# A change to a kernel

A Trainium2 kernel in raw Bass. Each change is traced through the code before it is run; then its result is given, and at the end why.

## The inputs

From the reference program:

~~~python
D_MODEL = 1024
BATCH = 1
SEQ = 512
DEPTH = 2
HEAD_DIM = 64
A_HEADS = 8
A_KV_HEADS = 2
B_HEADS = 8
B_KV_HEADS = 2
IDX_HEADS = 8
IDX_DIM = 64
WINDOW = 128
BLOCK = 128
TOPK_MAX = 256
ROPE_THETA = 10000.0
D_FF = ((-(-8 * D_MODEL // 3)) + 255) // 256 * 256
ALPHA = (2.0 * DEPTH) ** 0.25
BETA = (8.0 * DEPTH) ** -0.25
A_Q = A_HEADS * HEAD_DIM
A_KV = A_KV_HEADS * HEAD_DIM
B_Q = B_HEADS * HEAD_DIM
B_KV = B_KV_HEADS * HEAD_DIM
I_Q = IDX_HEADS * IDX_DIM
I_K = IDX_DIM
I_W = IDX_HEADS
_PIECES = [A_Q, A_KV, A_KV, B_Q, B_KV, B_KV, I_Q, I_K]
SPLITS = [int(v) for v in np.cumsum(_PIECES)]
D_IN = SPLITS[-1] + I_W
kernel_name = "hybrid_swa_sink_dsa_deepnorm_adaln"
_drawn_inputs = setup_inputs
def setup_inputs(seed: int = 0) -> dict:
    key = jax.random.key(seed)
    ks = jax.random.split(key, 20)
    f32 = jnp.float32
    nrm = lambda k, shape, s: jax.random.normal(k, shape, f32) * s
    x = nrm(ks[0], (BATCH, SEQ, D_MODEL), 1.0)
    c = nrm(ks[1], (BATCH, D_MODEL), 1.0)
    offset = jax.random.randint(ks[2], (BATCH, 1), 0, 1024, dtype=jnp.int32)
    positions = offset + jnp.arange(SEQ, dtype=jnp.int32)[None, :]
    w_ada = nrm(ks[3], (DEPTH, D_MODEL, 6 * D_MODEL), 0.5 * D_MODEL ** -0.5)
    b_ada = nrm(ks[4], (DEPTH, 6 * D_MODEL), 0.01)
    col_scale = np.ones((D_IN,), np.float32)
    col_scale[SPLITS[1]:SPLITS[2]] = BETA
    col_scale[SPLITS[4]:SPLITS[5]] = BETA
    w_in = nrm(ks[5], (DEPTH, D_MODEL, D_IN), D_MODEL ** -0.5) * jnp.asarray(col_scale)
    attn_sinks = nrm(ks[6], (DEPTH, A_HEADS), 1.0)
    g_a = 1.0 + nrm(ks[7], (DEPTH, A_Q), 0.02)
    g_b = 1.0 + nrm(ks[8], (DEPTH, B_Q), 0.02)
    w_o = nrm(ks[9], (DEPTH, A_Q + B_Q, D_MODEL), BETA * (A_Q + B_Q) ** -0.5)
    ln1_g = 1.0 + nrm(ks[10], (DEPTH, D_MODEL), 0.02)
    ln1_b = nrm(ks[11], (DEPTH, D_MODEL), 0.02)
    w_gate = nrm(ks[12], (DEPTH, D_MODEL, D_FF), D_MODEL ** -0.5)
    w_up = nrm(ks[13], (DEPTH, D_MODEL, D_FF), D_MODEL ** -0.5)
    w_down = nrm(ks[14], (DEPTH, D_FF, D_MODEL), BETA * D_FF ** -0.5)
    ln2_g = 1.0 + nrm(ks[15], (DEPTH, D_MODEL), 0.02)
    ln2_b = nrm(ks[16], (DEPTH, D_MODEL), 0.02)
    return {"x": x, "c": c, "positions": positions, "w_ada": w_ada, "b_ada": b_ada,
            "w_in": w_in, "attn_sinks": attn_sinks, "g_a": g_a, "g_b": g_b, "w_o": w_o,
            "ln1_g": ln1_g, "ln1_b": ln1_b, "w_gate": w_gate, "w_up": w_up, "w_down": w_down,
            "ln2_g": ln2_g, "ln2_b": ln2_b}
def setup_inputs(seed=0):
    import zlib
    import numpy as np
    out = dict(_drawn_inputs(seed))
    spreads = {}
    factors = {'attn_sinks': 4.013, 'g_a': 6.032, 'g_b': 5.72}
    for name, (base, spread) in spreads.items():
        noise = np.random.default_rng([zlib.crc32(name.encode()), seed]).standard_normal(out[name].shape)
        drawn = base * np.exp(spread * noise) if base else spread * noise
        out[name] = __import__('jax').numpy.asarray(drawn.astype(out[name].dtype))
    for name, factor in factors.items():
        out[name] = (out[name] * factor).astype(out[name].dtype)
    return out
~~~

## The kernel

This version passes the check below. Parts that the changes do not touch are left out, as marked.

~~~python
from contextlib import ExitStack
import numpy as np
import concourse.bass as bass
from concourse import mybir
F32 = mybir.dt.float32
F32R = mybir.dt.float32r
I32 = mybir.dt.int32
ALU = mybir.AluOpType
ACT = mybir.ActivationFunctionType
P = 128
D_MODEL, SEQ, DEPTH = 1024, 512, 2
HD = 64
HEADS = 8
# ... lines 14 to 20 left out
T = SEQ // P
KD = D_MODEL // P
HALF = D_MODEL // 2
FC = D_FF // P
FG = (12, FC - 12)
PW = 1024
CW = (512, 328, 512, 256, 512)
CK = (2, 2, 2, 4, 2)
CP = tuple(KD // k for k in CK)
C0P = tuple(sum(CP[:c]) for c in range(5))
WO_P = sum(CP)
GU_P = (WO_P + 8, WO_P + 8 + 2 * FG[0] + FG[0])
DN_P = (GU_P[0] + 2 * FG[0], GU_P[1] + 2 * FG[1])
NP = DN_P[1] + FG[1]
RING = 4
assert NP % RING == 0 and NP == 92 and D_MODEL == 1024 and SEQ == 512
PHASES = [(C0P[c], CP[c]) for c in range(5)] + [(WO_P, 4), (WO_P + 4, 4)]
# ... lines 38 to 43 left out
IDX_TILES = (3, 2, 1)
WO0_ORDER = (0, 3, 1, 2)
SC_AT = (None, 0, 256, 640)
SC_W = 1152
# ... lines 48 to 70 left out
ROUND_TILES = {i: [t for t in IDX_TILES if i in ROUNDS_AT[t]] for i in range(64)}
MASKS_AT = {36: (1,), 41: (3,), 54: (2,)}
SH1, SC1, SH2, SC2, GT1, GT2 = range(6)
# ... lines 74 to 83 stand in the diff
CUT = -3.1e38
NEG = -1.0e38
def keys_of(unit):
# ... lines 87 to 89 left out
def build_trunk(nc, x, c_col, positions, inv_freq, weights, w_ada, b_ada, b_gate, ln_col, ln_row, sinks, g_col, out):
    with ExitStack() as ctx:
        def sb(name, shape, dt=F32, on=ctx):
            return on.enter_context(nc.sbuf_tensor(name, shape, dt))
        def sem(name):
            return ctx.enter_context(nc.semaphore(name))
        bank = [ctx.enter_context(nc.psum_tensor(f"bank{i}", [P, 512], F32)) for i in range(8)]
        w_raw = sb("w_raw", [P, RING, PW])
        w_hi = sb("w_hi", [P, RING, PW], F32R)
        w_lo = sb("w_lo", [P, RING, PW], F32R)
        xs = sb("xs", [P, T, D_MODEL])
        hT_hi = sb("hT_hi", [P, KD, SEQ], F32R)
        hT_lo = sb("hT_lo", [P, KD, SEQ], F32R)
        scratch = sb("scratch", [P, PW])
        ada_w = sb("ada_w", [P, RING, PW])
        ada_acc = sb("ada_acc", [P, 2, PW])
# ... lines 106 to 108 left out
        ident = sb("ident", [P, P])
# ... lines 110 to 113 left out
        cc = sb("cc", [P, 2, KD])
        modb = sb("modb", [P, 6 * DEPTH, KD])
        mod = sb("mod", [P, 6 * DEPTH, KD])
        lnc = sb("lnc", [P, 2 * DEPTH, 2, KD])
        hcoef = sb("hcoef", [P, 2 * DEPTH, 2, KD])
        gcol = sb("gcol", [P, DEPTH, 2, 4])
        nsink = sb("nsink", [P, DEPTH, HEADS])
# ... lines 121 to 133 left out
        with ExitStack() as att:
# ... lines 135 to 142 left out
            scores = sb("scores", [P, SC_W], on=att)
# ... lines 144 to 146 left out
        angles = pq[:, 1, 0:2]
        queries = qT[:].rearrange("p a b s -> p (a b s)")
        keys = kT[:].rearrange("p a b s -> p (a b s)")
        first_ada = [ada_w[:, n, :] for n in range(RING)]
# ... lines 151 to 154 left out
        first_ada += [pk[:].rearrange("p t n -> p (t n)"), g_row[:]]
        with ExitStack() as ffn:
            gu_hi = sb("gu_hi", [P, FG[0], SEQ], F32R, on=ffn)
            gu_lo = sb("gu_lo", [P, FG[0], SEQ], F32R, on=ffn)
            silu_g = sb("silu_g", [P, 2, SEQ], on=ffn)
            gu = sb("gu", [P, 2, SEQ], on=ffn)
# ... lines 161 to 167 stand in the diff
        pos_in = sem("pos_in")
        row_in = sem("row_in")
        c_in = sem("c_in")
# ... lines 171 to 174 left out
        hi_ready = sem("hi_ready")
        lo_ready = sem("lo_ready")
        piece_used = sem("piece_used")
# ... lines 178 to 180 left out
        h_scaled_dve = sem("h_scaled_dve")
        h_scaled_act = sem("h_scaled_act")
        h_hi = sem("h_hi")
        h_lo = sem("h_lo")
# ... lines 185 to 222 left out
        gu_lo_ready = sem("gu_lo_ready")
        ada_used = sem("ada_used")
        ada_half = sem("ada_half")
# ... lines 226 to 231 stand in the diff
        late_coef = sem("late_coef")
        late_transposed = sem("late_transposed")
        late_scaled_dve = sem("late_scaled_dve")
        late_scaled_act = sem("late_scaled_act")
        late_hi = sem("late_hi")
        late_lo = sem("late_lo")
# ... lines 238 to 242 left out
        rope_angle = sem("rope_angle")
        rope_table = sem("rope_table")
        def mod_column(g, k, n):
# ... lines 246 to 253 stand in the diff
            return g % 2 if g < 5 else int(g not in (9, 11))
        def converted(l, p):
            return l * NP + p + 1
# ... lines 257 to 266 left out
        def wait_phase(eng, l, q, t):
            if place(q, t) < T - 1:
                eng.wait_ge(tile_done, l * 33 + 3 * q + place(q, t) + 1)
            else:
                eng.wait_ge(piece_used, used(l, PHASES[q][0] + PHASES[q][1] - 1))
        def dve_chunks(stage, t):
            return 0 if stage > 0 and t < 2 else 4
        def scaled_dve(stage, t):
            return t + 1 if stage == 0 else T + 2 * (stage - 1) + max(t - 1, 0)
        def h_part(stage, t):
            return gt_row if stage == 0 and t % 2 else scratch
# ... lines 278 to 282 left out
        def at_tile(stage, t):
            return T * stage + t + 1
# ... lines 285 to 339 left out
        def _(sp):
            for n in range(2 * KD):
                sp.dma_start(first_ada[n][:, 0:EARLY], w_ada[n // KD, n % KD][:, 0:EARLY])\
                    .then_inc(ada_first_in[n], 16)
            def load_x(t):
# ... lines 345 to 360 stand in the diff
                    sp.wait_ge(lo_ready, i * RING + (s - RING + 1))
                    sp.dma_start(w_raw[:, s, :], weights[i * RING + s]).then_inc(raw_in[s], 16)
            for t in range(T):
                for half in range(2):
                    sp.wait_ge(out_ready, 2 * t + half + 1)
                    cols = slice(half * HALF, (half + 1) * HALF)
                    sp.dma_start(out[t][:, cols], xs[:, t, cols]).then_inc(out_done, 16)
            sp.wait_ge(out_done, 16 * 2 * T)
        @block.gpsimd
        def _(pool):
            fetched = [2 * KD]
            def ada_fetch(upto):
                while fetched[0] < upto:
# ... lines 374 to 377 left out
                    pool.dma_start(ada_w[:, n % RING, :], w_ada[n // KD, n % KD]).then_inc(ada_in[n % RING], 16)
# ... lines 379 to 423 left out
            def ln_rows(stage):
                if stage > 1:
                    pool.wait_ge(affine_done, at_tile(stage - 2, T - 1))
# ... lines 427 to 429 left out
            nc.gpsimd.memset(ident[:], 0.0).then_inc(pool_step, 1)
# ... lines 431 to 439 left out
            summed = 0
            for part, cols in enumerate((slice(0, EARLY), LATE)):
# ... lines 442 to 448 stand in the diff
                                                first_ada[n if i else first][:, cols], ALU.add)\
                            .then_inc(ada_summed, 1)
# ... lines 451 to 507 left out
        def _(pe):
# ... lines 509 to 516 left out
            def transpose_x(stage, t, b0):
# ... lines 518 to 520 left out
                else:
                    pe.wait_ge(xhat_ready, at_tile(stage - 1, t))
                if t >= 2:
                    pe.wait_ge(h_scaled_dve, scaled_dve(stage, t - 2))
                    pe.wait_ge(h_scaled_act, at_tile(stage, t - 2))
# ... lines 526 to 529 left out
            def reduce_mod(g, b):
                pe.wait_ge(ada_used, (g + 1) * KD)
                for k in range(KD):
                    m = pe.matmul(bank[b][:, k:k + 1], ada_acc[:, g % 2, k * P:(k + 1) * P], ones[:, 0:1],
                                  start=True, stop=True)
# ... lines 535 to 559 stand in the diff
                                          start=not vector and g == 0 and k == KE, stop=vector,
                                          skip_group_check=True)
                        if vector:
                            m.then_inc(mod_reduced, 1)
            def early_transpose(t):
                pe.wait_ge(x_in[t], 16)
                pe.wait_ge(consts, 4)
                if t == 1:
                    pe.wait_ge(early_taken, 2)
                if t >= 2:
# ... lines 570 to 584 stand in the diff
                    pe.matmul(bank[7][:, 0:2 * P], ident[:], band[:], start=True, stop=True)
            def spread_gate(l, which, b):
                g = ADA_ORDER.index((l, (GT1, GT2)[which]))
                pe.wait_ge(ada_used, (g + 1) * KD)
                for half in range(2):
                    m = pe.matmul(bank[b + half][:], ones[:], ada_acc[:, acc_of(g), half * 512:(half + 1) * 512],
                                  start=True, stop=True)
                m.then_inc(gt_spread, 1)
            def fresh_piece(dst, l, p, a_hi, a_lo, rows, k0, nk, width, first, last):
                s = slot(l, p)
                pe.wait_ge(hi_ready, converted(l, p))
# ... lines 596 to 599 left out
                pe.wait_ge(lo_ready, converted(l, p))
# ... lines 601 to 605 left out
            def accumulate(l, q, j0, j1, a_hi, a_lo, nk, width, wait_tile, wait_rows=None):
                p0, n = PHASES[q]
# ... lines 608 to 628 left out
            def finish_tile(l, q, t, a_hi, a_lo, wait_tile):
                p0, n = PHASES[q]
# ... lines 631 to 648 left out
            def project_first(l):
                p0, n = PHASES[0]
                def block(t, j):
# ... lines 652 to 665 left out
                    if t == T - 1:
                        m.then_inc(piece_used, 1)
# ... lines 668 to 675 left out
            def open_first():
                p0, n = PHASES[0]
                def product(t, k, a, w, first=False, last=False):
                    at = (k % CK[0]) * CW[0]
                    return pe.matmul(bank[BANKS[0] + t][:], a[:, k, t * P:(t + 1) * P],
                                     w[:, slot(0, p0 + k // CK[0]), at:at + CW[0]], start=first, stop=last)
                def pairs(t, j, a, w):
# ... lines 683 to 740 stand in the diff
                    else:
                        if l == 0:
# ... lines 743 to 745 left out
                accumulate(l, c, j0, j1, hT_hi, hT_lo, CK[c], CW[c], wait_tile)
            def finish_queries(l, t):
                p0, n = PHASES[2]
                rows = slice(t * P, (t + 1) * P)
                for j in range(2, n):
                    if t == 0:
                        wait_piece(l, p0 + j)
# ... lines 753 to 758 left out
                    if t == T - 1:
                        m.then_inc(piece_used, 1)
# ... lines 761 to 906 left out
            def out_first(l, t):
                p0, n = PHASES[WO0]
# ... lines 909 to 951 left out
            def gate_up(l, g):
# ... lines 953 to 982 left out
                def product(j, cols):
                    s = (s0 + j) % RING
                    for k in range(KD):
                        w = slice(k * P, (k + 1) * P)
                        m = split_product(bank[b0 + j][:, cols], w_hi[:, s, w], w_lo[:, s, w],
                                          hT_hi[:, k, cols], hT_lo[:, k, cols], k == 0, k == KD - 1)
                    return m
# ... lines 990 to 1013 left out
            def down(l, g, half):
                q = DN00 + 2 * g + half
                last = (g, half) == (1, 1)
# ... lines 1017 to 1019 left out
                def wait_tile(t):
# ... lines 1021 to 1024 left out
                    elif q == DN00 and t == T - 1:
                        pe.wait_ge(mod_taken, ADA_COLUMNS)
# ... lines 1027 to 1041 left out
                for t in range(T):
                    finish_tile(l, q, t, gu_hi, gu_lo, wait_tile)
                    if l + 1 < DEPTH and t > 0:
# ... lines 1045 to 1057 stand in the diff
                if l == 0:
                    open_first()
                else:
# ... lines 1061 to 1113 left out
        def _(act):
            conv = [0]
            def convert(l, upto):
                while conv[0] < min(l * NP + upto, DEPTH * NP):
                    p = conv[0]
                    if WO_P <= p % NP < WO_P + 8:
                        act.wait_ge(weight_gained, 8 * l + p % NP - WO_P + 1)
                    else:
                        act.wait_ge(raw_in[p % RING], 16 * (p // RING + 1))
                    act.wait_ge(piece_used, p + 1)
                    nc.scalar.activation(w_hi[:, p % RING, :], w_raw[:, p % RING, :], ACT.Copy).then_inc(hi_ready, 1)
                    conv[0] += 1
            def build_h(stage, t, b0, upto):
# ... lines 1127 to 1134 left out
                for k in range(dve_chunks(stage, t), KD):
                    m = nc.scalar.activation(h_part(stage, t)[:, k * P:(k + 1) * P],
                                             bank[b0 + 2 * (t % 2) + k // 4][:, (k % 4) * P:(k % 4 + 1) * P],
                                             ACT.Identity, scale=hcoef[:, stage, 0, k:k + 1],
                                             bias=hcoef[:, stage, 1, k:k + 1])
# ... lines 1140 to 1146 left out
            def evacuate(l, c, t):
# ... lines 1148 to 1155 left out
                elif c == 1:
# ... lines 1157 to 1163 left out
                    nc.scalar.activation(wi[:, t, :], src[:, HD + 2 * P:HD + 2 * P + HEADS], ACT.Copy,
                                         scale=HEADS ** -0.5 * HD ** -0.5).then_inc(proj_evac, 1)
# ... lines 1166 to 1185 left out
            def relu(l, i, h):
                act.wait_ge(idx_scored, 24 * l + 8 * i + h + 1)
                part = index_bank(h)[:, 0:(IDX_TILES[i] + 1) * P]
# ... lines 1189 to 1242 left out
            def feed(l, g):
                p0 = GU_P[g]
                f0 = gu_before(l, g)
                s0 = slot(l, p0)
                with act.Fori(0, FG[g] // 2) as i:
                    for f in range(2):
                        act.wait_ge(piece_used, i * 4 + used(l, p0 + 2 * f))
                        nc.scalar.activation(silu_g[:, f, :], bank[GU_BANK[g] + 2 * f][:], ACT.Silu)\
                            .then_inc(gate_read, 1)
                        for j in (2 * f + 4, 2 * f + 5):
                            s = (s0 + j) % RING
                            act.wait_ge(raw_in[s], i * 16 + 16 * ((l * NP + p0 + j) // RING + 1))
                            act.wait_ge(piece_used, i * 4 + (l * NP + p0 + j + 1))
                            nc.scalar.activation(w_hi[:, s, :], w_raw[:, s, :], ACT.Copy).then_inc(hi_ready, 1)
                        act.wait_ge(gu_ready, i * 2 + (f0 + f + 1 + 2))
                        nc.scalar.activation(gu_hi[:, bass.ds(i * 2 + f, 1), :], gu[:, f:f + 1, :], ACT.Copy)\
                            .then_inc(gu_hi_ready, 1)
                conv[0] += 4 * (FG[g] // 2)
            def build_early(t, upto):
# ... lines 1262 to 1270 stand in the diff
                act.wait_ge(h_scaled_act, at_tile(0, t))
                act.wait_ge(h_scaled_dve, scaled_dve(0, t))
                nc.scalar.activation(hT_hi[:, 0:KE, t * P:(t + 1) * P],
# ... lines 1274 to 1293 stand in the diff
            act.dma_start(angles[:, 0, 32:36].bitcast(I32), positions).then_inc(pos_in, 16)
            for dst, src in ((modb[:], b_ada), (lnc[:], ln_col), (gcol[:], g_col)):
                act.dma_start(dst, src).then_inc(small_in, 16)
            act.dma_start(nsink[:], sinks.to_broadcast([P, DEPTH, HEADS])).then_inc(small_in, 16)
            act.wait_ge(c_in, 16)
            nc.scalar.activation(cc[:, 1, :], cc[:, 0, :], ACT.Silu).then_inc(rope_table, 1)
            nc.scalar.sem_inc(gate_read, 2)
            act.wait_ge(rope_table, 1)
            for n in SUM_FIRST[0] + SUM_FIRST[1]:
# ... lines 1303 to 1320 stand in the diff
                        convert(l, C0P[2] + 2)
                    for t in range(T):
# ... lines 1323 to 1372 left out
        def _(dve):
# ... lines 1374 to 1376 left out
            def step(ins):
                steps[0] += 1
                ins.then_inc(dve_step, 1)
                dve.wait_ge(dve_step, steps[0])
            def convert(l, upto):
                while conv[0] < min(l * NP + upto, DEPTH * NP):
                    p = conv[0]
                    dve.wait_ge(hi_ready, p + 1)
                    if WO_P + 4 <= p % NP < WO_P + 8:
                        dve.wait_ge(weight_gained, 8 * l + p % NP - WO_P + 1)
                        dve.wait_ge(lo_ready, p)
                    nc.vector.tensor_tensor(w_lo[:, p % RING, :], w_raw[:, p % RING, :],
                                            w_hi[:, p % RING, :].bitcast(F32), ALU.subtract).then_inc(lo_ready, 1)
                    conv[0] += 1
# ... lines 1391 to 1394 left out
                        dve.wait_ge(ada_used, n)
                    ada_piece(n, k, g)
# ... lines 1397 to 1433 stand in the diff
                    .then_inc(early_taken, 1)
                dve.wait_ge(early_taken, 2)
# ... lines 1436 to 1444 stand in the diff
                                               in1=lnc[:, 0, 0, ks], op0=ALU.add, op1=ALU.mult)
                step(nc.vector.scalar_tensor_tensor(out=hcoef[:, 0, 1, ks], in0=mod[:, 1, ks], scalar=1.0,
                                                    in1=lnc[:, 0, 1, ks], op0=ALU.add, op1=ALU.mult))
                nc.vector.tensor_tensor(hcoef[:, 0, 1, ks], hcoef[:, 0, 1, ks], mod[:, 0, ks], ALU.add)\
                    .then_inc(ready, 1)
                dve.wait_ge(ready, 1)
# ... lines 1451 to 1457 stand in the diff
                m.then_inc(h_scaled_dve, 1)
            def split_early(t):
                dve.wait_ge(h_hi, at_tile(0, t))
                cols = slice(t * P, (t + 1) * P)
# ... lines 1462 to 1477 stand in the diff
                if k == 0:
                    if g == 11:
# ... lines 1480 to 1484 left out
                else:
                    nc.vector.scalar_tensor_tensor(out=acc, in0=ada_w[:, n % RING, :], scalar=cc[:, 1, k:k + 1],
                                                   in1=acc, op0=ALU.mult, op1=ALU.add).then_inc(ada_used, 1)
            def take_mod(g, b):
# ... lines 1489 to 1496 left out
                m.then_inc(mod_taken, 1)
# ... lines 1498 to 1548 left out
            def add_index_head(l, i, h):
# ... lines 1550 to 1553 left out
                part = index_bank(h)[:, 0:w]
# ... lines 1555 to 1714 left out
            def affine(stage, t):
                dve.wait_ge(row_in, 32 * stage)
                dve.wait_ge(x_transposed, at_tile(stage, t))
                step(nc.vector.tensor_tensor(xs[:, t, :], xs[:, t, :], g_row[:], ALU.mult))
                nc.vector.tensor_tensor(xs[:, t, :], xs[:, t, :], b_row[:], ALU.add).then_inc(affine_done, 1)
                dve.wait_ge(affine_done, at_tile(stage - 1, t))
            def rope_tables():
                two_pi = 2.0 * np.pi
                c1 = np.float32(np.round(two_pi * 2 ** 8) / 2 ** 8)
                c2 = np.float32(np.round((two_pi - float(c1)) * 2 ** 20) / 2 ** 20)
                c3 = np.float32(two_pi - float(c1) - float(c2))
                magic = 1.5 * 2 ** 23
                pos_f = top8[:, 0, 0:T]
                step(nc.vector.tensor_copy(pos_f, angles[:, 0, 32:36].bitcast(I32)))
                ang = angles[:, 0, 64:192]
                for t in range(T):
# ... lines 1731 to 1737 stand in the diff
                step(nc.vector.tensor_scalar(turns, turns, -magic, None, ALU.add))
                r = angles[:, 1, 0:256]
                for i in range(2):
                    m = nc.vector.scalar_tensor_tensor(out=r[:, i * 128:(i + 1) * 128],
                                                       in0=turns[:, i * 128:(i + 1) * 128], scalar=-float(c1),
                                                       in1=ang, op0=ALU.mult, op1=ALU.add)
# ... lines 1744 to 1750 stand in the diff
                step(nc.vector.tensor_scalar(r[:, 128:256], r[:, 128:256], float(np.float32(np.pi / 2)), None,
                                             ALU.add))
                pi = float(np.nextafter(np.float32(np.pi), np.float32(0)))
                nc.vector.tensor_scalar(r, r, pi, -pi, ALU.min, ALU.max).then_inc(rope_angle, 1)
            def rope_signs():
                dve.wait_ge(rope_table, 2)
                s = angles[:, 1, 0:128].rearrange("p (t d) -> p t d", t=T)
                c = angles[:, 1, 128:256].rearrange("p (t d) -> p t d", t=T)
                nc.vector.tensor_scalar(sin_t[:, :, 0:32], s, -1.0, None, ALU.mult)
                nc.vector.tensor_copy(sin_t[:, :, 32:64], s)
                nc.vector.tensor_copy(cos_t[:, :, 0:32], c)
                nc.vector.tensor_copy(cos_t[:, :, 32:64], c).then_inc(tables_ready, 1)
                dve.wait_ge(tables_ready, 1)
# ... lines 1764 to 1794 left out
            def feed(l, g):
                p0 = GU_P[g]
# ... lines 1797 to 1816 left out
                for i0, i1 in ((0, 1), (1, 5), (5, 6)) if with_ada else ((0, FG[g] // 2),):
                    with dve.Fori(i0, i1) as i:
                        for f in range(2):
# ... lines 1820 to 1824 left out
                            nc.vector.tensor_tensor(gu[:, f, :], bank[GU_BANK[g] + 2 * f + 1][:], silu_g[:, f, :],
                                                    ALU.mult).then_inc(gu_ready, 1)
                            low_half(i, 2 * f + 5)
                            dve.wait_ge(gu_hi_ready, i * 2 + (f0 + f + 1))
                            at = bass.ds(i * 2 + f, 1)
# ... lines 1830 to 1833 left out
                        if with_ada and i1 == 5:
                            dve.wait_ge(mod_reduced, i + 4)
                            nc.vector.tensor_tensor(mod[:, bass.ds(i + 4, 1), :],
                                                    bank[3][:, 0:KD].unsqueeze(1),
                                                    modb[:, bass.ds(i + 4, 1), :], ALU.add).then_inc(mod_taken, 1)
                if with_ada:
                    dve.wait_ge(mod_taken, ADA_COLUMNS)
                conv[0] += 4 * (FG[g] // 2)
            nc.vector.sem_inc(gu_ready, 2)
            dve.wait_ge(consts, 4)
# ... lines 1844 to 1851 stand in the diff
            first_coefficients(0, KE, coef_ready)
# ... lines 1853 to 1878 stand in the diff
                    convert(l, C0P[1] + 2)
                    for t in range(2, T):
                        rope_direct(t)
                    convert(l, C0P[1] + 3)
# ... lines 1883 to 1964 left out
    for half in range(2):
        cols = slice(half * HALF, (half + 1) * HALF)
# ... lines 1967 to 2001 left out
    before = np.concatenate([np.stack([one, zero])[None], rows[:-1]])
# ... lines 2003 to 2026 left out
~~~

## The check

Each version is built for the chip and then run in the instruction-level simulator with its race detector on. The run must end, and the outputs must be finite and agree with the reference within bounds. A version can fail by a data race, a semaphore race, a deadlock, NaN or inf, wrong values, a read of memory that it has not written, or a refusal by the build. The simulator fills memory that was never written with NaN and refuses most reads of bytes that still belong to an earlier tile.

## Change 1, to the kernel above

~~~diff
--- before.py
+++ after.py
@@ -74,10 +74,11 @@
 ADA_ORDER = ((0, SH1), (0, SC1), (0, SH2), (0, GT1), (0, SC2), (1, SH1), (1, SC1), (1, SH2), (1, SC2),
              (0, GT2), (1, GT1), (1, GT2))
 ADA_COLUMNS = 8
-SUM_FIRST = ((1, 3, 5, 7), (8, 9, 10, 11))
-VECTOR_FIRST = ((0, 2, 4, 6), (12, 13, 14, 15))
+SUM_FIRST = ((1, 3, 6), (8, 9, 11))
+VECTOR_FIRST = ((0, 2, 4, 5, 7), (10, 12, 13, 14, 15))
 MOD_WIDE = (P, 64)
-KE = 6
+KE = 4
+KH = KE // 2
 EARLY = KE * P
 LATE = slice(EARLY, D_MODEL)
 TAKEN = -3.3e38
@@ -161,7 +162,6 @@
             ztmp = sb("ztmp", [P, HALF], on=ffn)
         raw_in = [sem(f"raw_in{i}") for i in range(RING)]
         ada_first_in = [sem(f"ada_first_in{i}") for i in range(2 * KD)]
-        ada_late_in = [sem(f"ada_late_in{i}") for i in range(2)]
         ada_in = [sem(f"ada_in{i}") for i in range(RING)]
         x_in = [sem(f"x_in{i}") for i in range(T)]
         small_in = sem("small_in")
@@ -226,6 +226,7 @@
         ada_scaled = sem("ada_scaled")
         ada_summed = sem("ada_summed")
         mod_taken = sem("mod_taken")
+        late_taken = sem("late_taken")
         early_reduced = sem("early_reduced")
         early_taken = sem("early_taken")
         late_sum = sem("late_sum")
@@ -246,8 +247,10 @@
             b, at = (2 + k // 4, (k % 4) * P) if g == 0 else (6, k * 64)
             return bank[b][:, at:at + n]
         def late_column(g, k, n):
-            at = (2 * g + k - KE) * 64
+            at = (KE * g + k - KE) * 64
             return bank[4][:, at:at + n]
+        def late_bank(k):
+            return bank[KE + (k + 1 - KE) % 4]
         def columns_to(g):
             return sum(v not in (GT1, GT2) for _, v in ADA_ORDER[:g + 1])
         def acc_of(g):
@@ -345,16 +348,15 @@
                 sp.dma_start(xs[:, t, :], x[t]).then_inc(x_in[t], 16)
             def load_w(s):
                 sp.dma_start(w_raw[:, s, :], weights[s]).then_inc(raw_in[s], 16)
+            load_w(0)
             load_x(0)
-            load_w(0)
             load_w(1)
             load_x(1)
-            load_w(2)
             load_x(2)
             load_x(3)
             for n in range(2 * KD):
-                sp.dma_start(first_ada[n][:, LATE], w_ada[n // KD, n % KD][:, LATE])\
-                    .then_inc(ada_late_in[n // KD], 16)
+                sp.dma_start(first_ada[n][:, LATE], w_ada[n // KD, n % KD][:, LATE]).then_inc(ada_first_in[n], 16)
+            load_w(2)
             load_w(3)
             with sp.Fori(1, DEPTH * NP // RING) as i:
                 for s in range(RING):
@@ -442,7 +444,7 @@
                 for g in range(2):
                     first, total = SUM_FIRST[g][:2]
                     for i, n in enumerate(SUM_FIRST[g][1:]):
-                        pool.wait_ge(ada_scaled, 8 * part + 4 * g + i + 2)
+                        pool.wait_ge(ada_scaled, 6 * part + 3 * g + i + 2)
                         if i > 0:
                             pool.wait_ge(ada_summed, summed)
                         nc.gpsimd.tensor_tensor(first_ada[total][:, cols], first_ada[total][:, cols],
@@ -535,25 +537,23 @@
                 m.then_inc(mod_reduced, 1)
             def first_mod(g, vector, first):
                 if not vector:
-                    pe.wait_ge(ada_summed, 3 * (g + 1))
+                    pe.wait_ge(ada_summed, 2 * (g + 1))
                 part = ada_acc[:, g, :] if vector else first_ada[SUM_FIRST[g][1]]
                 for k in range(KE):
-                    if vector and k % 4 == 0:
-                        pe.wait_ge(ada_half, 8 * (g + 1) - 1 + k // 4)
+                    if vector and k == 0:
+                        pe.wait_ge(ada_half, 5 * (g + 1))
                     m = pe.matmul(mod_column(g, k, MOD_WIDE[g]), part[:, k * P:(k + 1) * P],
                                   ones[:, 0:MOD_WIDE[g]], start=first and k % (512 // MOD_WIDE[g]) == 0,
                                   stop=not first, skip_group_check=True)
                 if not first:
                     m.then_inc(early_reduced, 1)
             def late_mod():
-                pe.wait_ge(h_scaled_dve, scaled_dve(0, 2))
-                pe.wait_ge(h_scaled_act, at_tile(0, 2))
                 for vector in (False, True):
                     for g in range(2):
                         if vector:
-                            pe.wait_ge(late_sum, 4 * (g + 1))
+                            pe.wait_ge(late_sum, 5 * (g + 1))
                         else:
-                            pe.wait_ge(ada_summed, 6 + 3 * (g + 1))
+                            pe.wait_ge(ada_summed, 4 + 2 * (g + 1))
                         part = ada_acc[:, g, :] if vector else first_ada[SUM_FIRST[g][1]]
                         for k in range(KE, KD):
                             m = pe.matmul(late_column(g, k, 64), part[:, k * P:(k + 1) * P], ones[:, 0:64],
@@ -570,15 +570,12 @@
                     pe.wait_ge(h_scaled_dve, scaled_dve(0, t - 2))
                     pe.wait_ge(h_scaled_act, at_tile(0, t - 2))
                 for k in range(KE):
-                    m = pe.transpose(bank[4 + 2 * (t % 2) + k // 3][:, (k % 3) * P:(k % 3 + 1) * P],
+                    m = pe.transpose(bank[4 + 2 * (t % 2) + k // KH][:, (k % KH) * P:(k % KH + 1) * P],
                                      xs[:, t, k * P:(k + 1) * P], ident[:])
                 m.then_inc(x_transposed, 1)
-            def late_transpose():
-                pe.wait_ge(h_scaled_dve, scaled_dve(0, T - 1))
-                pe.wait_ge(h_scaled_act, at_tile(0, T - 1))
-                for k in range(KE, KD):
-                    for t in range(T):
-                        m = pe.transpose(bank[k][:, t * P:(t + 1) * P], xs[:, t, k * P:(k + 1) * P], ident[:])
+            def late_transpose(k):
+                for t in range(T):
+                    m = pe.transpose(late_bank(k)[:, t * P:(t + 1) * P], xs[:, t, k * P:(k + 1) * P], ident[:])
                 m.then_inc(late_transposed, 1)
             def keep_clock(count):
                 for n in range(count):
@@ -683,58 +680,67 @@
                     for k in range(CK[0] * j, CK[0] * (j + 1)):
                         m = product(t, k, a, w, k == 0 and a is hT_hi and w is w_hi)
                     return m
+                early = range(KE // CK[0])
                 pe.wait_ge(h_hi, at_tile(0, 0))
-                for j in range(2):
-                    pe.wait_ge(hi_ready, converted(0, p0 + j))
-                    pairs(0, j, hT_hi, w_hi)
+                pe.wait_ge(hi_ready, converted(0, p0))
+                pairs(0, 0, hT_hi, w_hi)
                 early_transpose(1)
                 pe.wait_ge(lo_ready, converted(0, p0))
                 pairs(0, 0, hT_hi, w_lo)
                 pe.wait_ge(h_lo, at_tile(0, 0))
-                for j in range(2):
-                    pairs(0, j, hT_lo, w_hi)
+                pairs(0, 0, hT_lo, w_hi)
+                pe.wait_ge(hi_ready, converted(0, p0 + 1))
+                pairs(0, 1, hT_hi, w_hi)
+                pairs(0, 1, hT_lo, w_hi)
+                early_transpose(2)
                 pe.wait_ge(lo_ready, converted(0, p0 + 1))
                 pairs(0, 1, hT_hi, w_lo)
-                pe.wait_ge(hi_ready, converted(0, p0 + 2))
-                pairs(0, 2, hT_hi, w_hi)
-                pairs(0, 2, hT_lo, w_hi)
-                early_transpose(2)
-                pe.wait_ge(lo_ready, converted(0, p0 + 2))
-                pairs(0, 2, hT_hi, w_lo)
                 for t in range(1, T):
                     pe.wait_ge(h_hi, at_tile(0, t))
-                    for j in range(n - 1):
+                    for j in early:
                         pairs(t, j, hT_hi, w_hi)
                     if t == 1:
                         early_transpose(T - 1)
                     pe.wait_ge(h_lo, at_tile(0, t))
-                    for j in range(n - 1):
+                    for j in early:
                         pairs(t, j, hT_lo, w_hi)
                         m = pairs(t, j, hT_hi, w_lo)
                         if t == T - 1:
                             m.then_inc(piece_used, 1)
-                    if t == T - 2:
-                        late_mod()
-                        late_transpose()
+                pe.wait_ge(h_scaled_dve, scaled_dve(0, T - 1))
+                pe.wait_ge(h_scaled_act, at_tile(0, T - 1))
+                for k in range(KE, KD - 1):
+                    late_transpose(k)
+                late_mod()
+                pe.wait_ge(late_taken, 2)
+                late_transpose(KD - 1)
+                j = KE // CK[0]
                 pe.wait_ge(late_hi, 1)
-                pe.wait_ge(hi_ready, converted(0, p0 + n - 1))
-                for t in range(T):
-                    for k in range(KE, KD):
-                        product(t, k, hT_hi, w_hi)
-                    if t == 0:
-                        pe.wait_ge(lo_ready, converted(0, p0 + n - 1))
-                    for k in range(KE, KD):
-                        product(t, k, hT_hi, w_lo)
-                    if t == 0:
-                        pe.wait_ge(late_lo, 1)
-                    for k in range(KE, KD):
-                        m = product(t, k, hT_lo, w_hi, last=k == KD - 1)
+                pe.wait_ge(hi_ready, converted(0, p0 + j))
+                for t in range(T):
+                    pairs(t, j, hT_hi, w_hi)
+                pe.wait_ge(late_lo, 1)
+                for t in range(T):
+                    pairs(t, j, hT_lo, w_hi)
+                pe.wait_ge(lo_ready, converted(0, p0 + j))
+                for t in range(T):
+                    m = pairs(t, j, hT_hi, w_lo)
+                m.then_inc(piece_used, 1)
+                pe.wait_ge(late_hi, 2)
+                pe.wait_ge(hi_ready, converted(0, p0 + j + 1))
+                pe.wait_ge(late_lo, 2)
+                pe.wait_ge(lo_ready, converted(0, p0 + j + 1))
+                for t in range(T):
+                    pairs(t, j + 1, hT_hi, w_hi)
+                    pairs(t, j + 1, hT_lo, w_hi)
+                    for k in range(KD - CK[0], KD):
+                        m = product(t, k, hT_hi, w_lo, last=k == KD - 1)
                     m.then_inc(tile_done if t < T - 1 else piece_used, 1)
             def project(l, c, j0, j1):
                 def wait_tile(t):
                     if c == 1 and l == 0:
-                        pe.wait_ge(late_scaled_dve, 1)
-                        pe.wait_ge(late_scaled_act, 1)
+                        pe.wait_ge(late_scaled_dve, 2)
+                        pe.wait_ge(late_scaled_act, 2)
                     elif c == 1:
                         pe.wait_ge(h_scaled_dve, scaled_dve(2 * l, T - 1))
                         pe.wait_ge(h_scaled_act, at_tile(2 * l, T - 1))
@@ -1045,13 +1051,13 @@
                         transpose_x(2 * l + 2, t - 1, 4)
             pe.wait_ge(consts, 4)
             pe.wait_ge(ada_scaled, 2)
-            keep_clock(11)
+            keep_clock(4)
             first_mod(0, True, True)
             first_mod(0, False, False)
             keep_clock(6)
             first_mod(1, False, True)
+            keep_clock(2)
             first_mod(1, True, False)
-            pe.wait_ge(rope_table, 2)
             early_transpose(0)
             keep_clock(3)
             for l in range(DEPTH):
@@ -1262,9 +1268,9 @@
                 act.wait_ge(coef_ready, 1)
                 act.wait_ge(x_transposed, at_tile(0, t))
                 parts_free(act, 0, t)
-                for k in range(3, KE):
+                for k in range(KH, KE):
                     m = nc.scalar.activation(h_part(0, t)[:, k * P:(k + 1) * P],
-                                             bank[4 + 2 * (t % 2) + 1][:, (k - 3) * P:(k - 2) * P],
+                                             bank[4 + 2 * (t % 2) + 1][:, (k - KH) * P:(k - KH + 1) * P],
                                              ACT.Identity, scale=hcoef[:, 0, 0, k:k + 1], bias=hcoef[:, 0, 1, k:k + 1])
                 m.then_inc(h_scaled_act, 1)
                 convert(0, upto)
@@ -1274,20 +1280,22 @@
                                      h_part(0, t)[:, 0:EARLY].rearrange("p (k s) -> p k s", k=KE), ACT.Copy)\
                     .then_inc(h_hi, 1)
             def scale_late(g):
-                act.wait_ge(ada_late_in[g], 16 * KD)
                 for n in SUM_FIRST[g]:
+                    act.wait_ge(ada_first_in[n], 32)
                     nc.scalar.activation(first_ada[n][:, LATE], first_ada[n][:, LATE], ACT.Copy,
                                          scale=cc[:, 1, n % KD:n % KD + 1]).then_inc(ada_scaled, 1)
-            def build_late():
+            def build_late(i):
+                k = KE + 2 * i
+                part = h_part(0, i)
                 act.wait_ge(late_coef, 1)
-                act.wait_ge(late_transposed, 1)
-                act.wait_ge(h_lo, at_tile(0, 2))
-                act.wait_ge(h_hi, at_tile(0, 2))
-                nc.scalar.activation(scratch[:, 0:512], bank[KE][:], ACT.Identity, scale=hcoef[:, 0, 0, KE:KE + 1],
-                                     bias=hcoef[:, 0, 1, KE:KE + 1]).then_inc(late_scaled_act, 1)
-                act.wait_ge(late_scaled_act, 1)
-                act.wait_ge(late_scaled_dve, 1)
-                nc.scalar.activation(hT_hi[:, KE:KD, :], scratch[:].rearrange("p (k s) -> p k s", k=2), ACT.Copy)\
+                act.wait_ge(late_transposed, 2 * i + 1)
+                act.wait_ge(h_lo, at_tile(0, 2 + i))
+                act.wait_ge(h_hi, at_tile(0, 2 + i))
+                nc.scalar.activation(part[:, 0:512], late_bank(k)[:], ACT.Identity, scale=hcoef[:, 0, 0, k:k + 1],
+                                     bias=hcoef[:, 0, 1, k:k + 1]).then_inc(late_scaled_act, 1)
+                act.wait_ge(late_scaled_act, i + 1)
+                act.wait_ge(late_scaled_dve, i + 1)
+                nc.scalar.activation(hT_hi[:, k:k + 2, :], part[:].rearrange("p (k s) -> p k s", k=2), ACT.Copy)\
                     .then_inc(late_hi, 1)
             act.dma_start(cc[:, 0, :], c_col).then_inc(c_in, 16)
             act.dma_start(angles[:, 0, 0:32], inv_freq.to_broadcast([P, 32])).then_inc(pos_in, 16)
@@ -1303,18 +1311,19 @@
                 act.wait_ge(ada_first_in[n], 16)
                 nc.scalar.activation(first_ada[n][:, 0:EARLY], first_ada[n][:, 0:EARLY], ACT.Copy,
                                      scale=cc[:, 1, n % KD:n % KD + 1]).then_inc(ada_scaled, 1)
-            act.wait_ge(rope_angle, 1)
-            nc.scalar.activation(angles[:, 1, 0:256], bank[5][:, 0:2 * P], ACT.Sin).then_inc(rope_table, 1)
             convert(0, 1)
             build_early(0, 1)
             convert(0, 2)
-            build_early(1, 3)
-            build_early(2, 3)
+            for t in range(1, T):
+                build_early(t, 2)
             scale_late(0)
-            build_early(T - 1, 3)
             scale_late(1)
-            convert(0, 4)
-            build_late()
+            convert(0, 3)
+            build_late(0)
+            build_late(1)
+            convert(0, C0P[1] + 2)
+            act.wait_ge(rope_angle, 1)
+            nc.scalar.activation(angles[:, 1, 0:256], scores[:, 2 * P:4 * P], ACT.Sin).then_inc(rope_table, 1)
             for l in range(DEPTH):
                 for c in range(2):
                     if c == 1:
@@ -1397,37 +1406,31 @@
             def first_vector(g):
                 for i, n in enumerate(VECTOR_FIRST[g]):
                     dve.wait_ge(ada_first_in[n], 16)
-                    for half in range(2):
-                        cols = slice(half * HALF, min((half + 1) * HALF, EARLY))
-                        part = bank[half][:, 0:cols.stop - cols.start]
-                        done = 8 * g + 2 * i + half
-                        out = ada_acc[:, g, cols] if n == VECTOR_FIRST[g][-1] else part
-                        c = cc[:, 1, n % KD:n % KD + 1]
-                        if i == 0:
-                            if g > 0:
-                                dve.wait_ge(ada_half, 8)
-                            m = nc.vector.tensor_scalar(out, first_ada[n][:, cols], c, None, ALU.mult)
-                        else:
-                            dve.wait_ge(ada_half, done - 1)
-                            m = nc.vector.scalar_tensor_tensor(out=out, in0=first_ada[n][:, cols], scalar=c,
-                                                               in1=part, op0=ALU.mult, op1=ALU.add)
-                        m.then_inc(ada_half, 1)
+                    part = bank[0][:]
+                    out = ada_acc[:, g, 0:EARLY] if n == VECTOR_FIRST[g][-1] else part
+                    c = cc[:, 1, n % KD:n % KD + 1]
+                    dve.wait_ge(ada_half, 5 * g + i)
+                    if i == 0:
+                        m = nc.vector.tensor_scalar(out, first_ada[n][:, 0:EARLY], c, None, ALU.mult)
+                    else:
+                        m = nc.vector.scalar_tensor_tensor(out=out, in0=first_ada[n][:, 0:EARLY], scalar=c,
+                                                           in1=part, op0=ALU.mult, op1=ALU.add)
+                    m.then_inc(ada_half, 1)
             def late_vector(g):
-                dve.wait_ge(ada_late_in[g], 16 * KD)
                 acc = ada_acc[:, g, LATE]
                 for i, n in enumerate(VECTOR_FIRST[g]):
                     c = cc[:, 1, n % KD:n % KD + 1]
+                    dve.wait_ge(ada_first_in[n], 32)
                     if i == 0:
                         m = nc.vector.tensor_scalar(acc, first_ada[n][:, LATE], c, None, ALU.mult)
                     else:
-                        dve.wait_ge(late_sum, 4 * g + i)
+                        dve.wait_ge(late_sum, 5 * g + i)
                         m = nc.vector.scalar_tensor_tensor(out=acc, in0=first_ada[n][:, LATE], scalar=c, in1=acc,
                                                            op0=ALU.mult, op1=ALU.add)
                     m.then_inc(late_sum, 1)
             def take_early():
                 dve.wait_ge(early_reduced, 1)
-                nc.vector.tensor_tensor(mod[:, 0, 0:4], bank[2][:, 0:4 * P:P], modb[:, 0, 0:4], ALU.add)
-                nc.vector.tensor_tensor(mod[:, 0, 4:KE], bank[3][:, 0:(KE - 4) * P:P], modb[:, 0, 4:KE], ALU.add)\
+                nc.vector.tensor_tensor(mod[:, 0, 0:KE], bank[2][:, 0:KE * P:P], modb[:, 0, 0:KE], ALU.add)\
                     .then_inc(early_taken, 1)
                 dve.wait_ge(early_reduced, 2)
                 nc.vector.tensor_tensor(mod[:, 1, 0:KE], bank[6][:, 0:64 * KE:64], modb[:, 1, 0:KE], ALU.add)\
@@ -1436,9 +1439,10 @@
             def take_late():
                 dve.wait_ge(mod_reduced, 2)
                 for g in range(2):
-                    nc.vector.tensor_tensor(mod[:, g, KE:KD], bank[4][:, 128 * g:128 * (g + 1):64], modb[:, g, KE:KD],
-                                            ALU.add).then_inc(mod_taken, 1)
-                dve.wait_ge(mod_taken, 2)
+                    nc.vector.tensor_tensor(mod[:, g, KE:KD], bank[4][:, 256 * g:256 * (g + 1):64], modb[:, g, KE:KD],
+                                            ALU.add).then_inc(late_taken, 1)
+                dve.wait_ge(late_taken, 2)
+                nc.vector.sem_inc(mod_taken, 2)
             def first_coefficients(k0, k1, ready):
                 ks = slice(k0, k1)
                 nc.vector.scalar_tensor_tensor(out=hcoef[:, 0, 0, ks], in0=mod[:, 1, ks], scalar=1.0,
@@ -1451,7 +1455,7 @@
             def scale_early(t):
                 dve.wait_ge(x_transposed, at_tile(0, t))
                 parts_free(dve, 0, t)
-                for k in range(3):
+                for k in range(KH):
                     m = nc.vector.tensor_scalar(h_part(0, t)[:, k * P:(k + 1) * P],
                                                 bank[4 + 2 * (t % 2)][:, k * P:(k + 1) * P],
                                                 hcoef[:, 0, 0, k:k + 1], hcoef[:, 0, 1, k:k + 1], ALU.mult, ALU.add)
@@ -1462,16 +1466,20 @@
                 nc.vector.tensor_tensor(hT_lo[:, 0:KE, cols],
                                         h_part(0, t)[:, 0:EARLY].rearrange("p (k s) -> p k s", k=KE),
                                         hT_hi[:, 0:KE, cols].bitcast(F32), ALU.subtract).then_inc(h_lo, 1)
-            def build_late():
-                dve.wait_ge(late_transposed, 1)
-                dve.wait_ge(h_hi, at_tile(0, 2))
-                dve.wait_ge(h_lo, at_tile(0, 2))
-                k = KE + 1
-                nc.vector.tensor_scalar(scratch[:, 512:1024], bank[k][:], hcoef[:, 0, 0, k:k + 1],
+            def scale_late(i):
+                k = KE + 2 * i + 1
+                dve.wait_ge(late_transposed, 2 * i + 2)
+                dve.wait_ge(h_hi, at_tile(0, 2 + i))
+                dve.wait_ge(h_lo, at_tile(0, 2 + i))
+                nc.vector.tensor_scalar(h_part(0, i)[:, 512:1024], late_bank(k)[:], hcoef[:, 0, 0, k:k + 1],
                                         hcoef[:, 0, 1, k:k + 1], ALU.mult, ALU.add).then_inc(late_scaled_dve, 1)
-                dve.wait_ge(late_hi, 1)
-                nc.vector.tensor_tensor(hT_lo[:, KE:KD, :], scratch[:].rearrange("p (k s) -> p k s", k=2),
-                                        hT_hi[:, KE:KD, :].bitcast(F32), ALU.subtract).then_inc(late_lo, 1)
+            def split_late(i):
+                k = KE + 2 * i
+                dve.wait_ge(late_scaled_act, i + 1)
+                dve.wait_ge(late_scaled_dve, i + 1)
+                dve.wait_ge(late_hi, i + 1)
+                nc.vector.tensor_tensor(hT_lo[:, k:k + 2, :], h_part(0, i)[:].rearrange("p (k s) -> p k s", k=2),
+                                        hT_hi[:, k:k + 2, :].bitcast(F32), ALU.subtract).then_inc(late_lo, 1)
             def ada_piece(n, k, g):
                 dve.wait_ge(ada_in[n % RING], 16 * ((n - 2 * KD) // RING + 1))
                 acc = ada_acc[:, acc_of(g), :]
@@ -1731,7 +1739,7 @@
                     m = nc.vector.tensor_scalar(ang[:, t * 32:(t + 1) * 32], angles[:, 0, 0:32],
                                                 pos_f[:, t:t + 1], None, ALU.mult)
                 step(m)
-                turns = bank[4][:, P:3 * P]
+                turns = scores[:, 0:2 * P]
                 nc.vector.tensor_scalar(turns[:, 0:128], ang, 1.0 / two_pi, None, ALU.mult)
                 step(nc.vector.tensor_scalar(turns[:, 128:256], ang, 1.0 / two_pi, 0.25, ALU.mult, ALU.add))
                 step(nc.vector.tensor_scalar(turns, turns, magic, None, ALU.add))
@@ -1744,7 +1752,7 @@
                 step(m)
                 step(nc.vector.scalar_tensor_tensor(out=r, in0=turns, scalar=-float(c2), in1=r,
                                                     op0=ALU.mult, op1=ALU.add))
-                reduced = bank[5][:, 0:2 * P]
+                reduced = scores[:, 2 * P:4 * P]
                 step(nc.vector.scalar_tensor_tensor(out=reduced, in0=turns, scalar=-float(c3), in1=r,
                                                     op0=ALU.mult, op1=ALU.add))
                 r = reduced
@@ -1844,8 +1852,6 @@
             nc.vector.sem_inc(ada_used, 2 * KD)
             dve.wait_ge(rope_table, 1)
             first_vector(0)
-            dve.wait_ge(pos_in, 16 * 2)
-            rope_tables()
             first_vector(1)
             dve.wait_ge(small_in, 16 * 4)
             take_early()
@@ -1853,26 +1859,30 @@
             scale_early(0)
             convert(0, 1)
             split_early(0)
+            scale_early(1)
             convert(0, 2)
-            scale_early(1)
-            convert(0, 3)
             split_early(1)
             scale_early(2)
-            late_vector(0)
             split_early(2)
             scale_early(T - 1)
+            split_early(T - 1)
+            late_vector(0)
             late_vector(1)
-            split_early(T - 1)
-            convert(0, 4)
-            rope_signs()
-            step(nc.vector.tensor_scalar(nsink[:], nsink[:], -1.0, None, ALU.mult))
             take_late()
             first_coefficients(KE, KD, late_coef)
-            build_late()
+            scale_late(0)
+            scale_late(1)
+            split_late(0)
+            convert(0, 3)
+            split_late(1)
+            convert(0, C0P[1] + 1)
+            dve.wait_ge(pos_in, 16 * 2)
+            rope_tables()
+            step(nc.vector.tensor_scalar(nsink[:], nsink[:], -1.0, None, ALU.mult))
+            rope_signs()
             for l in range(DEPTH):
                 convert(l, 4)
                 if l == 0:
-                    convert(l, C0P[1] + 1)
                     for t in range(2):
                         rope_direct(t)
                     ada_group(2, 0, 2)
~~~

### Trace

1. Hunks in order.
 - Constants: `SUM_FIRST` becomes 3+3 and `VECTOR_FIRST` 5+5. `KE` goes 6 to 4, so EARLY = 512 and LATE = 512:1024.
 - Semaphores: `ada_late_in` is removed, `late_taken` is added.
 - Columns: `late_column` strides by 4 in bank 4; `late_bank(k)` is new.
 - SP: loads are reordered, and the late halves increment `ada_first_in[n]`.
 - Pool: `ada_scaled` counts change.
 - PE: `first_mod`, `late_mod`, `early_transpose`, `late_transpose(k)`, `open_first`, the `project` waits and `keep_clock` counts change; one `rope_table` wait is removed.
 - ACT: `build_early`, `scale_late`, `build_late(i)` and the main order change; Sin reads `scores`.
 - DVE: `first_vector` (bank 0), `late_vector`, `take_early`, `take_late`, `scale_early`, `scale_late`, `split_late`, rope operands and the main order change.

2. Index coverage. Group 0 is {1,3,6} with {0,2,4,5,7}, all of 0..7. Group 1 is {8,9,11} with {10,12,13,14,15}, all of 8..15. Nothing is missed or counted twice.

3. Pool counts. For part 0, g=0, the waits on `ada_scaled` are 2 and 3. For g=1 they are 5 and 6. For part 1 the last is 6+3+1+2 = 12. ACT produces six increments per part in this order. `ada_summed` reaches 4 after part 0 and 8 after part 1. PE waits 2, 4, then 6 and 8. These agree.

4. `first_vector`. At g=0, i=0 the wait is 0; at i=4 it is 4, and the output goes to `ada_acc[:, 0, 0:512]`. At g=1, i=0 the wait is 5, so the last read of bank 0 is over before it is overwritten. PE waits 5 and 10. Bank 0 is 512 fp32, exactly EARLY. Each VectorE instruction has one PSUM input. Does PE write bank 0 too soon? The first `pairs` waits `h_hi`, which follows coefficients made after both groups. This closes for the accumulator banks.

5. Early columns. For g=0, k=0..3 fill bank 2 at 0,128,256,384; start falls only at k=0, and later matmuls find their bits clear. For g=1 the columns are bank 6 at 0..192. `take_early` reads `0:512:128` and `0:256:64`, four each. `early_transpose(1)` reuses bank 6 after `early_taken` 2. The removed `rope_table` wait protected banks 4 and 5 from rope scratch; rope now works in `scores`, so that reader is gone.

6. SP and `ada_first_in`. The early loop runs `sp.dma_start(first_ada[n][:, 0:EARLY], ...)` with `.then_inc(ada_first_in[n], 16)` for n = 0..15. Then come `load_w(0)`, `load_x(0)`, `load_w(1)`, three more x loads, and the loop `sp.dma_start(first_ada[n][:, LATE], ...).then_inc(ada_first_in[n], 16)`. Does anything hold the second DMA for n until the first has landed? The printed bodies of `load_x` and `load_w` hold only a `dma_start`, and no SP wait appears before the Fori. Both DMAs on one semaphore can therefore be in flight.

7. Consumers of that semaphore. ACT has `act.wait_ge(ada_first_in[n], 16)` and DVE has `dve.wait_ge(ada_first_in[n], 16)` before reading the early half. The Trainium skill's DMA page says that each participating engine posts its own increment, that completion is not FIFO per issuing engine, and that two DMAs in flight sharing one semaphore let a wait pass before the first has fully landed. For n=0, a value of 16 could be 15 from the early copy and 1 from the late copy. That page orders a semaphore write after earlier writes of the same SDMA engine, which does not bind the other engines. So the level 16 can be met by different increments while part of the early half is outstanding. The final level 32 is unambiguous. The old code waited for all 128 on a separate `ada_late_in[g]`, so the ambiguity is new.

8. Could an indirect wait separate the two DMAs? Neither consumer's progress is awaited by SP before the late loop. By contrast, `w_raw` reloads wait `lo_ready`, and `x_in[t]` has one DMA each. The intervening x and weight loads provide only distance. The suspicion stands.

9. Late PE banks. `late_bank(4..7)` gives banks 5, 6, 7, 4. Before them PE waits `scaled_dve(0, 3)` and `at_tile(0, 3)`, so the early transposes in 4..7 have been read. `late_mod` fills bank 4 at 0..448; one start at the first matmul clears the bank's bits. `take_late` reads 0:256:64 and 256:512:64. `late_transpose(7)` reuses bank 4 only after `late_taken` 2. No bank collision follows.

10. Late halves. For i=0, ACT reads bank 5 after `late_transposed` 1 and DVE reads bank 6 after 2. For i=1, they read bank 7 after 3 and bank 4 after 4. `h_part(0,0)` is `scratch`, last used by tile 2; `h_part(0,1)` is `gt_row`, last used by tile 3; the waits are levels 3 and 4 of `h_hi` and `h_lo`. ACT copies after both scaled counts; DVE splits after `late_hi`. This closes.

11. Is there a cycle? DVE does both `scale_late` calls before `split_late(0)`. `scale_late(1)` needs only `late_transposed` 4, whose PE wait is `late_taken` 2, raised earlier on DVE. ACT's first late copy needs `late_scaled_dve` 1. PE then receives `late_hi`, `late_lo` and the weights. `piece_used` gets two increments in tile 3, then one for piece 2 and one for piece 3. ACT's conversions of pieces 4 and 5 need only pieces 0 and 1 used. No deadlock appears.

12. Rope. DVE writes `scores[:, 0:512]` after `take_late`, by which time the modulation sums have been consumed. ACT waits `rope_angle` before Sin; `rope_signs` waits `rope_table` 2. `sem_inc(mod_taken, 2)` follows the `late_taken` wait and preserves the total. The bodies using aliases are partly left out, but the printed waits show no fault here.

13. Weighing. Arithmetic, banks and handoffs close. The shared `ada_first_in[n]` does not: an intermediate wait of 16 stands against two unordered 16-count DMAs. That structure is present on every schedule, and the early consumers meet it first. A checker modelling DMAs of one queue as completing in order might accept it; otherwise the expected failure is a semaphore race.

Verdict before the run: it fails with a semaphore race (chance of passing: 25 in 100).

### Result

The version failed with a semaphore race.

~~~text
SemaphoreRace: SP (I-74) increments semaphore 104:ada_first_in0 from 16 to 32 and is not ordered after DVE (I-8220)'s wait for it >= 16, which can be met by SP (I-52) (incremented it to 16) and also by this update: on hardware the wait may pass after either.
~~~

## Trying a fix

Steps 6 to 8 found this. I-52 is SP's early-half copy for n = 0, I-74 its late-half copy on the same `ada_first_in0`, and I-8220 the DVE wait for 16. The repair must order each late increment after the sixteen early ones, on all sixteen semaphores.

~~~diff
--- before.py
+++ after.py
@@ -356,4 +356,5 @@
             load_x(3)
             for n in range(2 * KD):
+                sp.wait_ge(ada_first_in[n], 16)
                 sp.dma_start(first_ada[n][:, LATE], w_ada[n // KD, n % KD][:, LATE]).then_inc(ada_first_in[n], 16)
             load_w(2)
~~~

With SP waiting for 16 before each late copy, its increment is ordered after those that the ACT and DVE waits count, and levels 16 and 32 both become exact. The early copies depend on no consumer, so SP cannot deadlock there, and no semaphore is added. The remaining risk is a hidden fault: left-out waits may still assume old totals of `late_sum` or `ada_summed`, or the later rope work may meet an alias of `angles`. Chance of passing: 70 in 100.

The patched version passed the check.

The patched version passed, in the simulator and not on a chip, so no second fault showed behind the race; the forecast's fears about left-out waits were guesses and did not come true. The patch cures the fault. It gives up free issue: SP may not issue late copy n before early copies 0 to n have landed, nor `load_w(2)` before all sixteen have. "The repair must order" is too strong: counting the late copies apart would also do.

## Why change 1 failed

For a wait for at least a count, a further increment is safe when it is ordered after the wait, or after the increments that the wait counted. The checker's message applies this rule, and the late copies met neither condition. Before the change the late halves counted on `ada_late_in`, whose only waits were for the full `16 * KD`, so on `ada_first_in[n]` only the early copy counted.

The Trainium skill's DMA page says that two DMAs in flight on one semaphore can fill a count before the first has landed. It reports stale reads seen on trn2 in one test program, so a run on a chip could go wrong: DVE could scale an early half not fully arrived. Not run on a chip here.

The trace in hindsight. The verdict before the run was right. Steps 6 and 7 decided it: both DMAs counted on `ada_first_in[n]`, no SP wait between, and a wait of 16 that 15 plus 1 could meet. Step 8 closed the possible indirect wait.

Step 9's single start holds: the printed part of that matmul call shows `start=not vector and g == 0 and k == KE`, true for the first matmul alone. Three statements are too broad, without effect on the outcome. In step 4 not each VectorE instruction has a PSUM input: the one at i = 0 reads `first_ada[n]` and at most writes bank 0. In step 11 `scale_late(1)` does not need only `late_transposed` 4: it also waits for level 4 of `h_hi` and `h_lo`, as step 10 says. Nor do ACT's conversions of pieces 4 and 5 need only pieces 0 and 1 used: they also wait for the reloads on `raw_in`, which SP issues after its waits on `lo_ready`.

Steps 4 and 12 lean partly on left-out lines (the value of `BANKS`, the alias definitions); the patched version's pass shows no fault there. The message settles step 13's doubt whether the checker treats one queue's DMAs as completing in order: it does not here.

To carry over. When a change adds an increment to a semaphore that has waits for a lower count, check for each such wait that the new increment is ordered after the wait, or after the increments that the wait counts; otherwise the new increment can help to meet that wait too early.
